# A two-layer transformer trunk with mixed attention heads and routed experts

A Trainium2 kernel in raw Bass, and a series of changes to it. Each change is traced through the code, then its result is given.

`trunk` calls `_setup` once and then loops over `DEPTH` layers, each made of phases for projections, attention, output mixing and routing, experts and a second norm. A phase allocates its buffers and semaphores, gives its engines their own instruction streams in one `nc.Block`, and ends in `_restart`, which clears its semaphores and meets an all-engine barrier. In `_attention`, 16 heads of four query tiles make 64 units: PE writes scores into three PSUM tensors, the vector engine adds the bias and takes the row extreme, and the scalar engine exponentiates. PE then transposes the probabilities and multiplies them by the values, and the vector engine divides by the row sums. Pool adds the key penalty to the dsa bias, and counted semaphore waits order all of these hand-overs.

## The inputs

The reference program's inputs, by name, type and shape:

~~~text
x: float32 [1, 512, 1024]
positions: int32 [1, 512]
w_in: float32 [2, 1024, 2920]
mla_q_norm: float32 [2, 256]
mla_w_uq: float32 [2, 256, 576]
mla_kv_norm: float32 [2, 128]
mla_w_ukv: float32 [2, 128, 768]
w_out: float32 [2, 1024, 1024]
ln1_g: float32 [2, 1024]
ln1_b: float32 [2, 1024]
router_w: float32 [2, 1024, 64]
router_bias: float32 [2, 64]
exp_w1: float32 [2, 64, 1024, 256]
exp_w3: float32 [2, 64, 1024, 256]
exp_w2: float32 [2, 64, 256, 1024]
sh_w1: float32 [2, 1024, 256]
sh_w3: float32 [2, 1024, 256]
sh_w2: float32 [2, 256, 1024]
ln2_g: float32 [2, 1024]
ln2_b: float32 [2, 1024]
rel_bias: float32 [32, 10]
~~~

## The kernel

This version passes the check below. Parts that the changes do not touch are left out, as marked.

~~~python
import math
from contextlib import ExitStack
import numpy as np
import concourse.bass as bass
import concourse.mybir as mybir
from concourse.alu_op_type import AluOpType as ALU
F32 = mybir.dt.float32
I32 = mybir.dt.int32
F32R = mybir.dt.float32r
BF16 = mybir.dt.bfloat16
ACT = mybir.ActivationFunctionType
AX = mybir.AxisListType
P = 128
D, SEQ, DEPTH = 1024, 512, 2
NT = SEQ // P
KD = D // P
HD = 64
H_DIL, H_DSA, H_MLA = 6, 4, 6
DILATIONS = ((128, 1), (512, 4), (2048, 16))
H_IDX = 8
TOPK_KEYS = min(256, SEQ // 4)
RQ, RKV, NOPE, ROPE = 256, 128, 64, 32
MQ = NOPE + ROPE
N_BUCKETS, MAX_DISTANCE = 32, 2048
NE, TOPK, FF, SFF = 64, 8, 256, 256
ROUTED_SCALE = 2.5
ALPHA = (2 * DEPTH) ** 0.25
LN_EPS, RMS_EPS = 1e-5, 1e-6
SCALE = HD ** -0.5
MLA_SCALE = MQ ** -0.5
NEG = -1e30
TAKEN = -3e38
CAP = 100
MAX_PASSES = -(-SEQ // CAP)
NOT_ROUTED = 4096.0
ABSENT = 8192.0
PLACES = SEQ * TOPK
IDX, IDX_LOW, DEST, DEST_LOW, GATES = 0, 1, 2, 3, 4
PART = 8
TOKEN_AT = ROPE // 2
PLACE_AT = TOKEN_AT + NT
C_DQ, C_DK, C_DV = 0, 384, 768
C_SQ, C_SK, C_SV = 1152, 1408, 1664
C_IQ, C_IK, C_IW = 1920, 2432, 2496
C_CQ, C_CKV, C_KR = 2504, 2760, 2888
IN_WIDTH = 2920
REST_WIDTH = IN_WIDTH - C_IW
CHUNKS = ((C_IW, REST_WIDTH // 2), (C_IW + REST_WIDTH // 2, REST_WIDTH // 2), (C_IK, HD), (C_IQ, 256), (C_IQ + 256, 256),
          (0, 256), (256, 256), (512, 256), (C_DV, 192), (C_DV + 192, 192),
          (C_SQ, 256), (C_SK, 256), (C_SV, 256))
CHUNK_MAX = 256
IK_CHUNK = 2
REST0 = C_IW
PEN_AT = {1: 0, 2: 2 * P, 3: 5 * P}
PEN_COLUMNS = 9 * P
SPAN = P + SEQ - 1
# ... lines 57 to 88 left out
def _named(ctx, nc, names):
    return {n: ctx.enter_context(nc.semaphore(n)) for n in names.split()}
def _two_views(nc, ctx, name, shape):
    at = -(-nc.sbuf_base // 32) * 32
    loaded = ctx.enter_context(nc.sbuf_tensor(name, shape, F32))
    return loaded, nc.alloc_sbuf_tensor_at(name + "_lo", shape, F32R, offset=at)
def _restart(nc, sems):
    numbers = [s.num for s in sems.values()]
    span = range(min(numbers), max(numbers) + 1)
    nc.gpsimd.dma_reset(span)
    nc.gpsimd.sem_clear(span)
    nc.all_engine_barrier()
def _setup(nc, d, sb):
    with ExitStack() as ctx:
        S = _named(ctx, nc, "consts_in x_in table_in positions_in bias_psum bias_row bias_row_out flip0_in flip1_in flip2_in flip3_in flip4_in mask_in bias_turned bias_out bias_stored "
                            "angle quarter sines numbers tokens")
        raw = ctx.enter_context(nc.sbuf_tensor("raw_table", [N_BUCKETS, 10], F32))
        onehot = ctx.enter_context(nc.sbuf_tensor("onehot", [N_BUCKETS, SPAN + 1], F32))
        addend = ctx.enter_context(nc.sbuf_tensor("addend", [10, SPAN + 1], F32))
        brow = ctx.enter_context(nc.sbuf_tensor("brow", [10, SPAN + 1], F32))
        pos_i = ctx.enter_context(nc.sbuf_tensor("pos_i", [P, NT], I32))
        pos_f = ctx.enter_context(nc.sbuf_tensor("pos_f", [P, NT], F32))
        ang = ctx.enter_context(nc.sbuf_tensor("ang", [P, NT, 2, ROPE // 2], F32))
        turns = ctx.enter_context(nc.sbuf_tensor("turns", [P, NT, ROPE // 2], F32))
        turns_i = ctx.enter_context(nc.sbuf_tensor("turns_i", [P, NT, ROPE // 2], I32))
        once = ctx.enter_context(nc.sbuf_tensor("once", [P, P + 2 * CAP + PART], F32))
        bias = ctx.enter_context(nc.sbuf_tensor("bias_set", [P, 10, SEQ], F32))
        flipped = ctx.enter_context(nc.sbuf_tensor("flipped", [P, 10, SEQ], F32))
        ps = ctx.enter_context(nc.psum_tensor("ps_bias", [P, 2, 512], F32))
        ps_f = [ctx.enter_context(nc.psum_tensor(f"ps_flip{i}", [P, 512], F32)) for i in range(4)]
# ... lines 119 to 147 left out
            def _(pe):
                pe.wait_ge(S["table_in"], 48)
                for c in range(2):
                    pe.matmul(ps[0:10, c, 0:half], raw[:], onehot[:, c * half:(c + 1) * half],
                              start=True, stop=True).then_inc(S["bias_psum"], 1)
                pe.wait_ge(S["consts_in"], 32)
                for h in range(10):
                    if h % 2 == 0:
                        pe.wait_ge(S[f"flip{h // 2}_in"], 16)
                    if h >= 4:
                        pe.wait_ge(S["bias_out"], h - 3)
                    pe.matmul(ps_f[h % 4][:], once[:, 0:P], flipped[:, h, :], start=True, stop=True
                              ).then_inc(S["bias_turned"], 1)
# ... lines 161 to 206 left out
            def _(act):
                act.wait_ge(S["quarter"], 1)
                act.activation(sb["rope"][:], ang[:], ACT.Sin).then_inc(S["sines"], 1)
                for h in range(10):
                    act.wait_ge(S["bias_turned"], h + 1)
                    act.copy(bias[:, h, :], ps_f[h % 4][:]).then_inc(S["bias_out"], 1)
        _restart(nc, S)
def _units():
# ... lines 215 to 224 left out
    u += [("sqk", m) for m in range(4)] + [("sv", t) for t in range(NT)]
    return u
BANKS1 = 8
LOWER_AT = {(3, 8): 7, (2, 0): 8, (2, 10): 9, (1, 6): 10}
def _projections(nc, d, sb, l):
    units = _units()
    place = {x: i for i, x in enumerate(units)}
    chunk_of = {"rest": lambda x: x[1], "ik": lambda x: IK_CHUNK, "iq": lambda x: 3 + x[1] // 2,
                "dqk": lambda x: 5 + x[1] // 2, "dv": lambda x: 8 + x[1], "sqk": lambda x: 10 + x[1] // 2,
                "sv": lambda x: 12}
    last_use = {chunk_of[x[0]](x): u for u, x in enumerate(units) if x[0] in chunk_of}
    split_after = {last_use[c - 2]: c for c in range(2, len(CHUNKS))}
    split_after[place[("rest", 0, 1)]] = 1
    with ExitStack() as ctx:
        S = _named(ctx, nc, "w_in w_hi w_lo xT_lo small_in unit_made unit_out rel_used "
                            "squares mean_squares root latent_ready dve_step q_roped k_roped pool_step kr_zero")
        wbuf = ctx.enter_context(nc.sbuf_tensor("wbuf", [P, KD, CHUNK_MAX], F32))
        w_hi = ctx.enter_context(nc.sbuf_tensor("w_hi", [P, 2, KD, CHUNK_MAX], F32R))
        w_lo = ctx.enter_context(nc.sbuf_tensor("w_lo", [P, 2, KD, CHUNK_MAX], F32R))
        xT_hi = ctx.enter_context(nc.sbuf_tensor("xT_hi", [P, KD, SEQ], F32R))
        xT_lo = ctx.enter_context(nc.sbuf_tensor("xT_lo", [P, KD, SEQ], F32R))
        w_uq = ctx.enter_context(nc.sbuf_tensor("w_uq", [P, 2, H_MLA * MQ], F32))
        w_ukv = ctx.enter_context(nc.sbuf_tensor("w_ukv", [P, H_MLA, 2, HD], F32))
        g_q = ctx.enter_context(nc.sbuf_tensor("g_q", [P, 2], F32))
        g_kv = ctx.enter_context(nc.sbuf_tensor("g_kv", [P, 1], F32))
        ikT = ctx.enter_context(nc.sbuf_tensor("ikT", [P, SEQ], F32))
        rest = ctx.enter_context(nc.sbuf_tensor("rest", [P, NT, IN_WIDTH - REST0], F32))
        cqT = ctx.enter_context(nc.sbuf_tensor("cqT", [P, 2, SEQ], F32))
        ckvT = ctx.enter_context(nc.sbuf_tensor("ckvT", [P, SEQ], F32))
        q_tm = ctx.enter_context(nc.sbuf_tensor("q_tm", [P, NT, H_MLA, MQ], F32))
        iqT = q_tm[:].rearrange("p t h c -> p (t h c)")[:, 0:4 * SEQ].rearrange("p (m s) -> p m s", m=4)
        rot = ctx.enter_context(nc.sbuf_tensor("rot", [P, 2, NT, H_MLA, ROPE // 2], F32))
        kr = ctx.enter_context(nc.sbuf_tensor("kr", [P, NT, MQ], F32))
        rel = ctx.enter_context(nc.sbuf_tensor("rel", [P, 2, SEQ], F32))
        score = ctx.enter_context(nc.sbuf_tensor("score", [P, PEN_COLUMNS], F32))
        top8 = ctx.enter_context(nc.sbuf_tensor("top8", [P, 8], F32))
        ms = ctx.enter_context(nc.sbuf_tensor("ms", [P, 2, NT], F32))
        ps = [ctx.enter_context(nc.psum_tensor(f"pp{i}", [P, 512], F32)) for i in range(BANKS1)]
# ... lines 263 to 270 left out
        with nc.Block() as block:
            @block.sync
            def _(sp):
                w = d["w_in"][bass.ds(l, 1)].rearrange("o (p k) c -> p (o k) c", k=KD)
                def chunk(c):
                    if c:
                        sp.wait_ge(S["w_lo"], c)
                    c0, n = CHUNKS[c]
                    sp.dma_start(wbuf[:, :, 0:n], w[:, :, c0:c0 + n]).then_inc(S["w_in"], 16)
                chunk(0)
                sp.dma_start(g_q[:], d["mla_q_norm"][bass.ds(l, 1)].rearrange("o (j p) -> p (o j)", p=P), allow_slow_non_contiguous=True).then_inc(S["small_in"], 16)
                sp.dma_start(g_kv[:], d["mla_kv_norm"][bass.ds(l, 1)].rearrange("o (j p) -> p (o j)", p=P), allow_slow_non_contiguous=True).then_inc(S["small_in"], 16)
                sp.dma_start(w_uq[:], d["mla_w_uq"][bass.ds(l, 1)].rearrange("o (j p) c -> p (o j) c", p=P)).then_inc(S["small_in"], 16)
                sp.dma_start(w_ukv[:].rearrange("p h a c -> p (h a c)"),
                             d["mla_w_ukv"][bass.ds(l, 1)].rearrange("o p c -> p (o c)")).then_inc(S["small_in"], 16)
                for c in range(1, len(CHUNKS)):
                    chunk(c)
            @block.tensor
            def _(pe):
                waited = set()
                for u, x in enumerate(units):
                    kind = x[0]
                    out = ps[u % BANKS1]
                    if u >= BANKS1:
                        pe.wait_ge(S["unit_out"], u - BANKS1 + 1)
                    if kind in chunk_of and chunk_of[kind](x) not in waited:
                        c = chunk_of[kind](x)
                        waited.add(c)
# ... lines 299 to 315 left out
                    elif kind in ("ik", "iq", "dqk", "sqk"):
                        m = x[1] % 2 if kind != "ik" else 0
                        cols = slice(m * P, (m + 1) * P)
                        for k in range(KD):
                            pe.matmul(out[:, :], wc_hi[:, k, cols], xT_hi[:, k, :], start=(k == 0), stop=False)
                            pe.matmul(out[:, :], wc_hi[:, k, cols], xT_lo[:, k, :], start=False, stop=False)
                            mm = pe.matmul(out[:, :], wc_lo[:, k, cols], xT_hi[:, k, :],
                                           start=False, stop=(k == KD - 1))
                    elif kind in ("cqT", "ckvT"):
                        if x == ("cqT", 0):
                            pe.wait_ge(S["latent_ready"], 2 * NT)
                        for t in range(NT):
                            src = cq[:, t, x[1] * P:(x[1] + 1) * P] if kind == "cqT" else ckv[:, t, :]
                            mm = pe.transpose(out[:, t * P:(t + 1) * P], src, ident)
                    elif kind == "idx":
                        i, g = x[1:]
                        if x == ("idx", 3, 0):
                            pe.wait_ge(S["unit_out"], place[("iq", 3)] + 1)
                        a = HD * (g % 2)
                        mm = pe.matmul(out[:, 0:P * (i + 1)], iqT[a:a + HD, g // 2, i * P:(i + 1) * P],
                                       ikT[a:a + HD, 0:P * (i + 1)], start=True, stop=True)
                    elif kind == "mq":
                        t, c2 = x[1:]
# ... lines 339 to 351 left out
                    elif kind == "qT":
                        if x[1] == 0:
                            pe.wait_ge(S["q_roped"], 2)
                        for t in range(NT):
                            mm = pe.transpose(out[0:MQ, t * P:(t + 1) * P], q_tm[:, t, x[1], :], ident)
                    elif kind == "krT":
                        pe.wait_ge(S["k_roped"], 2)
                        pe.wait_ge(S["kr_zero"], 1)
                        for t in range(NT):
                            mm = pe.transpose(out[0:MQ, t * P:(t + 1) * P], kr[:, t, :], ident)
# ... lines 362 to 369 left out
            def _(act):
# ... lines 371 to 376 left out
                for u, x in enumerate(units):
# ... lines 378 to 416 left out
                    elif kind == "dv":
                        o = act.copy(sb["dv"][:, x[2], x[1] * 192:x[1] * 192 + 192], src[:, 0:192])
                    elif kind == "sqk":
                        o = act.copy(sb["sqkT"][:, x[1], :], src[:, :])
                    elif kind == "sv":
                        o = act.copy(sb["sv"][:, x[1], :], src[:, 0:256])
                    o.then_inc(S["unit_out"], 1)
                    if x == ("xT", KD - 1):
# ... lines 425 to 427 left out
                    if x == ("rest", 1, NT - 1):
                        act.wait_ge(S["unit_out"], u + 1)
                        for t in range(NT):
                            if t:
                                act.wait_ge(S["squares"], 2 * t)
                            act.activation(junk[:, 0:RQ], cq[:, t, :], ACT.Square,
                                           accum_out=ms[:, 0, t:t + 1]).then_inc(S["squares"], 1)
                            act.wait_ge(S["squares"], 2 * t + 1)
                            act.activation(junk[:, 0:RKV], ckv[:, t, :], ACT.Square,
                                           accum_out=ms[:, 1, t:t + 1]).then_inc(S["squares"], 1)
                        act.wait_ge(S["mean_squares"], 2)
                        act.activation(ms[:], ms[:], ACT.Sqrt).then_inc(S["root"], 1)
            @block.vector
            def _(dve):
                steps = 0
                def step(i):
                    nonlocal steps
                    i.then_inc(S["dve_step"], 1)
                    steps += 1
                    dve.wait_ge(S["dve_step"], steps)
                def lower(c):
                    dve.wait_ge(S["w_hi"], c + 1)
                    raw, hi, lo = halves(c)
                    dve.tensor_tensor(lo, raw, hi.bitcast(F32), ALU.subtract).then_inc(S["w_lo"], 1)
                dve.memset(kr[:, :, 0:HD], 0.0).then_inc(S["kr_zero"], 1)
                for k in range(KD):
                    dve.wait_ge(S["unit_out"], k + 1)
                    dve.tensor_tensor(xT_lo[:, k, :], ps[k][:], xT_hi[:, k, :].bitcast(F32), ALU.subtract
                                      ).then_inc(S["xT_lo"], 1)
                for c in range(4):
                    lower(c)
                dve.wait_ge(S["squares"], 2 * NT)
                for j, n in enumerate((RQ, RKV)):
                    dve.tensor_scalar(ms[:, j, :], ms[:, j, :], 1.0 / n, RMS_EPS, ALU.mult, ALU.add
                                      ).then_inc(S["mean_squares"], 1)
                dve.wait_ge(S["root"], 1)
                step(dve.reciprocal(ms[:], ms[:]))
                for t in range(NT):
                    dve.tensor_scalar(cq[:, t, :], cq[:, t, :], ms[:, 0, t:t + 1], None, ALU.mult
                                      ).then_inc(S["latent_ready"], 1)
                    dve.tensor_scalar(ckv[:, t, :], ckv[:, t, :], ms[:, 1, t:t + 1], None, ALU.mult
                                      ).then_inc(S["latent_ready"], 1)
                for c in range(4, 7):
                    lower(c)
                n = 0
                for i in (3, 2, 1):
                    w = P * (i + 1)
                    sc = score[:, PEN_AT[i]:PEN_AT[i] + w]
                    for g in range(H_IDX):
                        dve.wait_ge(S["unit_out"], place[("idx", i, g)] + 1)
                        if g == 0:
                            o = dve.tensor_scalar(sc, rel[:, n % 2, 0:w], iw(i, g), None, ALU.mult)
                        else:
                            dve.wait_ge(S["rel_used"], n)
                            o = dve.scalar_tensor_tensor(out=sc, in0=rel[:, n % 2, 0:w], scalar=iw(i, g),
# ... lines 483 to 488 left out
                for i in (3, 2, 1):
# ... lines 490 to 496 left out
                    dve.tensor_scalar(sb["pen"][:, PEN_AT[i]:PEN_AT[i] + w], sc, TAKEN / 2, NEG, ALU.is_gt, ALU.mult)
                for c in range(11, len(CHUNKS)):
                    lower(c)
            @block.gpsimd
            def _(pool):
                steps = 0
                def step(i):
                    nonlocal steps
                    i.then_inc(S["pool_step"], 1)
                    steps += 1
                    pool.wait_ge(S["pool_step"], steps)
                half = ROPE // 2
                def rope(lo, hi, out_lo, out_hi, c, s, r, done):
                    step(pool.tensor_tensor(r[0], lo, s, ALU.mult))
                    step(pool.tensor_tensor(r[1], hi, s, ALU.mult))
                    step(pool.tensor_tensor(out_lo, lo, c, ALU.mult))
                    step(pool.tensor_tensor(out_hi, hi, c, ALU.mult))
                    pool.tensor_tensor(out_lo, out_lo, r[1], ALU.subtract).then_inc(done, 1)
                    pool.tensor_tensor(out_hi, out_hi, r[0], ALU.add).then_inc(done, 1)
                pool.wait_ge(S["unit_out"], place[("rest", 1, NT - 1)] + 1)
                rope(kraw[:, :, 0:half], kraw[:, :, half:ROPE], kr[:, :, HD:HD + half], kr[:, :, HD + half:MQ],
                     cos, sin, [rot[:, j, :, 0, :] for j in range(2)], S["k_roped"])
                pool.wait_ge(S["unit_out"], place[("mq", NT - 1, 1)] + 1)
                bc = lambda a: a.unsqueeze(2).to_broadcast([P, NT, H_MLA, half])
                lo, hi = q_tm[:, :, :, NOPE:NOPE + half], q_tm[:, :, :, NOPE + half:MQ]
                pool.wait_ge(S["k_roped"], 2)
                rope(lo, hi, lo, hi, bc(cos), bc(sin), [rot[:, j] for j in range(2)], S["q_roped"])
        _restart(nc, S)
def _attention(nc, d, sb, l):
    heads = ([("mla", h) for h in range(H_MLA)] + [("dil", h) for h in range(H_DIL)]
             + [("dsa", h) for h in range(H_DSA)])
    column = {"dil": 0, "dsa": H_DIL, "mla": H_DIL + H_DSA}
    units = [(kind, h, i) for kind, h in heads for i in range(NT)]
    NU = len(units)
    NS, NP, NTB = 3, 3, 2
    with ExitStack() as ctx:
        S = _named(ctx, nc, "scores_made logits_out probs_out turned probsT_out heads_made head_out "
                            "pen_added recips w_out_in bias_in")
        bias = ctx.enter_context(nc.sbuf_tensor("bias", [P, 10, SEQ], F32))
        neg = ctx.enter_context(nc.sbuf_tensor("neg_logits", [P, NS, SEQ], F32))
        probs = ctx.enter_context(nc.sbuf_tensor("probs", [P, NP, SEQ], F32))
        probsT = ctx.enter_context(nc.sbuf_tensor("probsT", [P, NTB, SEQ], F32))
        negmax = ctx.enter_context(nc.sbuf_tensor("negmax", [P, NU], F32))
        total = ctx.enter_context(nc.sbuf_tensor("total", [P, NU], F32))
        recip = ctx.enter_context(nc.sbuf_tensor("recip", [P, NU], F32))
        dsa_bias = ctx.enter_context(nc.sbuf_tensor("dsa_bias", [P, H_DSA, PEN_COLUMNS], F32))
        ps_s = [ctx.enter_context(nc.psum_tensor(f"ps_s{i}", [P, 512], F32)) for i in range(NS)]
        ps_t = [ctx.enter_context(nc.psum_tensor(f"ps_t{i}", [P, 512], F32)) for i in range(NTB)]
        ps_o = [ctx.enter_context(nc.psum_tensor(f"ps_o{i}", [P, NT, P], F32)) for i in range(2)]
        ident = sb["square"][:, 0:P]
        o_sb = sb["o"]
        at = PEN_AT
        def q_of(kind, h, i):
            cols = slice(i * P, (i + 1) * P)
            a = HD * (h % 2)
            if kind == "dil":
                return sb["dqkT"][a:a + HD, h // 2, cols]
            if kind == "dsa":
                return sb["sqkT"][a:a + HD, h // 2, cols]
            return sb["mqT"][0:MQ, h, cols]
        def k_of(kind, h, w):
            a = HD * (h % 2)
            if kind == "dil":
                return sb["dqkT"][a:a + HD, H_DIL // 2 + h // 2, 0:w]
            if kind == "dsa":
                return sb["sqkT"][a:a + HD, H_DSA // 2 + h // 2, 0:w]
            return sb["mkT"][0:MQ, h, 0:w]
        def v_of(kind, h, j):
            return sb[{"dil": "dv", "dsa": "sv", "mla": "mv"}[kind]][:, j, h * HD:(h + 1) * HD]
        def bias_of(kind, h, i):
            w = P * (i + 1)
            if kind == "mla":
                return sb["mask"][:, SEQ - w:SEQ]
            if kind == "dil" or i == 0:
                return bias[:, h + (H_DIL if kind == "dsa" else 0), SEQ - w:SEQ]
            return dsa_bias[:, h, at[i]:at[i] + w]
        with nc.Block() as block:
            @block.sync
            def _(sp):
                sp.dma_start(bias[:], d["bias_tiles"]).then_inc(S["bias_in"], 16)
                sp.dma_start(sb["w_out"][:], d["w_out"][bass.ds(l, 1)].rearrange("o (p k) c -> p (o k) c", k=KD)
                             ).then_inc(S["w_out_in"], 16)
                sp.wait_ge(S["w_out_in"], 16)
            @block.tensor
            def _(pe):
                def scores(u):
                    kind, h, i = units[u]
                    w = P * (i + 1)
                    if u >= NS:
                        pe.wait_ge(S["logits_out"], u - NS + 1)
                    pe.matmul(ps_s[u % NS][:, 0:w], q_of(kind, h, i), k_of(kind, h, w),
                              start=True, stop=True).then_inc(S["scores_made"], 1)
                def turn(u):
                    kind, h, i = units[u]
                    pe.wait_ge(S["probs_out"], u + 1)
                    for j in range(i + 1):
                        mm = pe.transpose(ps_t[u % NTB][:, j * P:(j + 1) * P], probs[:, u % NP, j * P:(j + 1) * P], ident)
                    mm.then_inc(S["turned"], 1)
                def values(u):
                    kind, h, i = units[u]
                    pe.wait_ge(S["probsT_out"], u + 1)
                    n = u // NT
                    if i == 0 and n >= 2:
                        pe.wait_ge(S["head_out"], n - 1)
                    for j in range(i + 1):
                        mm = pe.matmul(ps_o[n % 2][:, i, 0:HD], probsT[:, u % NTB, j * P:(j + 1) * P],
                                       v_of(kind, h, j), start=(j == 0), stop=(j == i))
                    mm.then_inc(S["heads_made"], 1)
# ... lines 605 to 614 left out
            def _(dve):
                def head_out(n):
                    kind, h = heads[n]
                    dve.wait_ge(S["probs_out"], NT * (n + 1))
                    dve.reciprocal(recip[:, NT * n:NT * n + NT], total[:, NT * n:NT * n + NT]).then_inc(S["recips"], 1)
                    dve.wait_ge(S["recips"], n + 1)
                    dve.wait_ge(S["heads_made"], NT * (n + 1))
                    c = (column[kind] + h) * HD
                    dve.tensor_tensor(o_sb[:, :, c:c + HD], ps_o[n % 2][:, :, 0:HD],
                                      recip[:, NT * n:NT * n + NT].unsqueeze(2).to_broadcast([P, NT, HD]),
                                      ALU.mult).then_inc(S["head_out"], 1)
                for u, (kind, h, i) in enumerate(units):
                    w = P * (i + 1)
                    dve.wait_ge(S["scores_made"], u + 1)
                    if u >= NS:
                        dve.wait_ge(S["probs_out"], u - NS + 1)
                    if kind == "dil" and h == 0 and i == 0:
                        dve.wait_ge(S["bias_in"], 16)
                    if kind == "dsa" and i:
                        dve.wait_ge(S["pen_added"], 3 * h + i)
                    dve.tensor_tensor_reduce(neg[:, u % NS, 0:w], ps_s[u % NS][:, 0:w], bias_of(kind, h, i),
                                             -(MLA_SCALE if kind == "mla" else SCALE), 3e38, ALU.add, ALU.min,
                                             negmax[:, u:u + 1]).then_inc(S["logits_out"], 1)
                    if i == 2 and u > NT:
                        head_out(u // NT - 1)
                head_out(len(heads) - 1)
            @block.scalar
            def _(act):
                def probs_t(u):
                    w = P * (units[u][2] + 1)
                    act.wait_ge(S["turned"], u + 1)
                    if u >= NTB:
                        act.wait_ge(S["heads_made"], u - NTB + 1)
                    act.copy(probsT[:, u % NTB, 0:w], ps_t[u % NTB][:, 0:w]).then_inc(S["probsT_out"], 1)
                for u, (kind, h, i) in enumerate(units):
                    w = P * (i + 1)
                    act.wait_ge(S["logits_out"], u + 1)
                    if u >= NP:
                        act.wait_ge(S["turned"], u - NP + 1)
                    act.activation(probs[:, u % NP, 0:w], neg[:, u % NS, 0:w], ACT.Exp, bias=negmax[:, u:u + 1],
                                   scale=-1.0, accum_out=total[:, u:u + 1]).then_inc(S["probs_out"], 1)
                    if u >= 1:
                        probs_t(u - 1)
                probs_t(NU - 1)
            @block.gpsimd
            def _(pool):
                pool.wait_ge(S["bias_in"], 16)
                for h in range(H_DSA):
                    for i in range(1, NT):
                        w = P * (i + 1)
                        pool.tensor_tensor(dsa_bias[:, h, at[i]:at[i] + w], bias[:, H_DIL + h, SEQ - w:SEQ],
                                           sb["pen"][:, PEN_AT[i]:PEN_AT[i] + w], ALU.add).then_inc(S["pen_added"], 1)
        _restart(nc, S)
NORM_SEMS = "row_sum mean variance variance_eps deviation inverse centred"
def _norm_squares(act, S, r, st, junk, t):
    act.wait_ge(S["mean"], t + 1)
    act.activation(junk[:], r, ACT.Square, bias=st[:, 1, t:t + 1], accum_out=st[:, 2, t:t + 1]).then_inc(S["variance"], 1)
def _norm_deviation(act, S, st, t):
    act.wait_ge(S["variance_eps"], t + 1)
    act.activation(st[:, 3, t:t + 1], st[:, 3, t:t + 1], ACT.Sqrt).then_inc(S["deviation"], 1)
def _norm_mean(dve, S, st, t):
    dve.wait_ge(S["row_sum"], t + 1)
# ... lines 677 to 691 left out
def _mix_and_route(nc, d, sb, l):
    with ExitStack() as ctx:
        S = _named(ctx, nc, NORM_SEMS + " norm_in small_in shared_in oT_made oT_out mixed mix_read x1_ready x1_out x1T_made x1T_out "
                            "logits_made exps up_made silu_out gated down_made acc_ready rows_cleared "
                            "ahead_in mask_ready pos_made pos_read route_step tables")
        T = lambda name, shape, dt=F32: ctx.enter_context(nc.sbuf_tensor(name, shape, dt))
# ... lines 698 to 713 left out
        ps = lambda name, shape: ctx.enter_context(nc.psum_tensor(name, shape, F32))
# ... lines 715 to 723 left out
        with nc.Block() as block:
            @block.sync
            def _(sp):
                row = lambda name, n: d[name][bass.ds(l, 1)].to_broadcast([P, n])
                sp.dma_start(gain[:], row("ln1_g", D)).then_inc(S["norm_in"], 16)
                sp.dma_start(shift[:], row("ln1_b", D)).then_inc(S["norm_in"], 16)
                sp.dma_start(rb[:], row("router_bias", NE)).then_inc(S["small_in"], 16)
                sp.dma_start(rw[:], d["router_w"][bass.ds(l, 1)].rearrange("o (p k) e -> p (o k) e", k=KD)).then_inc(S["small_in"], 16)
                for j, name in enumerate(("sh_w1", "sh_w3")):
                    sp.dma_start(w13[:, j], d[name][bass.ds(l, 1)].rearrange("o (p k) f -> p (o k) f", k=KD)).then_inc(S["shared_in"], 16)
                sp.dma_start(w2[:], d["sh_w2"][bass.ds(l, 1)].rearrange("o (m p) c -> p (o m) c", p=P)).then_inc(S["shared_in"], 16)
                _load_ahead(sp, d, sb, l, S["ahead_in"])
                for t in range(NT):
                    sp.wait_ge(S["x1_ready"], t + 1)
                    sp.dma_start(d["x1_rows"][t * P:(t + 1) * P, :], x_sb[:, t, :]).then_inc(S["x1_out"], 16)
                sp.wait_ge(S["x1_out"], 64)
                sp.wait_ge(S["ahead_in"], AHEAD)
            @block.gpsimd
            def _(pool):
                pool.memset(sb["rows"][:], 0.0).then_inc(S["rows_cleared"], 1)
                pool.wait_ge(S["rows_cleared"], 1)
            @block.tensor
            def _(pe):
# ... lines 747 to 849 left out
                def step(i):
                    nonlocal steps
                    i.then_inc(S["route_step"], 1)
                    steps += 1
                    dve.wait_ge(S["route_step"], steps)
# ... lines 855 to 915 left out
LAP = 8
SLOTS = 4
# ... lines 918 to 926 left out
    def has(self, k):
        return not self.known or 0 <= self.n + k < NE
    def times(self, slots):
        return self.lap * (LAP // slots) + self.step // slots + 1
# ... lines 931 to 938 left out
LAST = Turn(NE // LAP - 1, LAP - 1)
# ... lines 940 to 948 left out
EARLY_UP = 2
AHEAD = (1 + 2 * EARLY_UP) * 16
def _experts(nc, d, sb, l):
    with ExitStack() as ctx:
        S = _named(ctx, nc, "up0_in up1_in up2_in up3_in dn0_in dn1_in dn2_in dn3_in hot_ready picked_made index_ready "
# ... lines 954 to 956 left out
        T = lambda name, shape, dt=F32: ctx.enter_context(nc.sbuf_tensor(name, shape, dt))
# ... lines 958 to 973 left out
        ps = lambda name, shape: ctx.enter_context(nc.psum_tensor(name, shape, F32))
# ... lines 975 to 981 left out
        HALF = KD // 2
        with nc.Block() as block:
            @block.sync
            def _(sp):
                (w1, w3), w2d = _expert_weights(d)
                sp.wait_ge(S["dma_turns"], 3)
                def load(x):
                    e = bass.ds(l * NE + x.n, 1)
                    if x.has(-SLOTS):
                        sp.wait_ge(S["up_made"], x.n - SLOTS + 1)
                    if x.has(-EARLY_UP):
                        sp.dma_start(w13[x.slot][:, 0], w1[e].rearrange("o p k f -> p (o k) f")).then_inc(S[f"up{x.slot}_in"], 16)
                        sp.dma_start(w13[x.slot][:, 1], w3[e].rearrange("o p k f -> p (o k) f")).then_inc(S[f"up{x.slot}_in"], 16)
                    if x.has(-SLOTS):
                        sp.wait_ge(S["down_made"], x.n - SLOTS + 1)
                    if x.has(-1):
                        sp.dma_start(w2[x.slot], w2d[e].rearrange("o p j c -> p (o j) c")).then_inc(S[f"dn{x.slot}_in"], 16)
                _laps(sp, load)
                sp.wait_ge(S["rows_turned"], NE)
                sp.wait_ge(S["up_made"], NE - SLOTS + EARLY_UP)
                sp.wait_ge(S["down_made"], NE - SLOTS + 1)
                _load_ahead(sp, d, sb, l, S["ahead_in"])
                sp.wait_ge(S["ahead_in"], AHEAD)
            @block.gpsimd
            def _(pool):
                def gather(x):
                    pool.wait_ge(S["index_ready"], x.n + 1)
                    if x.has(-SLOTS):
                        pool.wait_ge(S["rows_turned"], x.n - SLOTS + 1)
                    pool.sem_inc(S["dma_turns"], 1)
                    pool.indirect_dma_start(rows[0:CAP, x.slot, :], None, d["x1_rows"],
                                            bass.IndirectOffsetOnAxis(ap=index[0:CAP, x.step, 0:1], axis=0),
                                            bounds_check=SEQ - 1, oob_is_err=False).then_inc(S[f"rows{x.slot}_in"], 16)
                def put(x):
                    pool.wait_ge(S["y_made"], x.n + 1)
                    pool.sem_inc(S["dma_turns"], 1)
                    pool.indirect_dma_start(d["y_rows"], bass.IndirectOffsetOnAxis(ap=index[0:CAP, x.step, 1:2], axis=0),
                                            y[0:CAP, x.slot, :], None, bounds_check=PLACES - 1, oob_is_err=False
                                            ).then_inc(S[f"y{x.slot}_out"], 16)
                for k in range(3):
                    gather(Turn(0, k))
                def step(x):
                    if x.has(-2):
                        put(x + -2)
                    if x.has(3):
                        gather(x + 3)
                _laps(pool, step)
                put(LAST + -1)
                put(LAST)
                for s in range(SLOTS):
                    pool.wait_ge(S[f"y{s}_out"], 16 * (NE // SLOTS))
            @block.tensor
            def _(pe):
# ... lines 1035 to 1052 left out
                def up(x, part):
# ... lines 1054 to 1061 left out
                    for k in range(HALF * part, HALF * part + HALF):
# ... lines 1063 to 1066 left out
                        mm = pe.matmul(ps_up[b][0:CAP], lo, w_hi, start=False, stop=(k == KD - 1))
                    mm.then_inc(S["up_made" if part else "half_made"], 1)
                def turn_hidden(x):
                    b = x.slot % 2
# ... lines 1071 to 1094 left out
                def step(x):
                    if x.has(3):
                        pick(x + 3)
                    up(x, 0)
                    if x.has(-1):
                        turn_hidden(x + -1)
                    up(x, 1)
                    if x.has(1):
                        turn_rows(x + 1)
                    if x.has(-1):
                        down(x + -1)
# ... lines 1106 to 1109 left out
            def _(dve):
# ... lines 1111 to 1132 left out
                def up_lo(x, half):
                    k = slice(HALF * half, HALF * half + HALF)
                    dve.wait_ge(S["up_hi_b" if half else "up_hi_a"], x.n + 1)
                    dve.tensor_tensor(w13_lo[x.slot][:, :, k, :], w13[x.slot][:, :, k, :], w13_hi[:, :, k, :].bitcast(F32),
                                      ALU.subtract).then_inc(S["up_lo_b" if half else "up_lo_a"], 1)
                def dn_lo(x):
                    dve.wait_ge(S["dn_hi"], x.n + 1)
                    dve.tensor_tensor(w2_lo[x.slot], w2[x.slot], w2_hi[:, x.slot % 2].bitcast(F32), ALU.subtract
                                      ).then_inc(S["dn_lo"], 1)
                def rows_lo(x):
                    b = x.slot % 2
                    for half, k in enumerate((slice(0, HALF), slice(HALF, KD))):
                        dve.wait_ge(S["rows_hi_b" if half else "rows_hi_a"], x.n + 1)
                        o = dve.tensor_tensor(rowsT_lo[:, b, k, :], ps_t[:, k, 0:CAP], rowsT_hi[:, b, k, :].bitcast(F32),
                                              ALU.subtract)
# ... lines 1148 to 1163 left out
                def step(x):
                    if x.has(4):
                        hots(x + 4)
                    if x.has(3):
                        indices(x + 3)
                    if x.has(-1):
                        hidden_lo(x + -1)
                    if x.has(1):
                        up_lo(x + 1, 0)
                    hide(x)
                    if x.has(1):
                        rows_lo(x + 1)
                        up_lo(x + 1, 1)
                    dn_lo(x)
# ... lines 1178 to 1183 left out
            def _(act):
                def up_hi(x, half):
                    k = slice(HALF * half, HALF * half + HALF)
                    if not half and x.has(-EARLY_UP):
                        act.wait_ge(S[f"up{x.slot}_in"], 32 * (x.times(SLOTS) - (1 if x.slot < EARLY_UP else 0)))
                    if x.has(-1):
                        act.wait_ge(S["up_made" if half else "half_made"], x.n)
                    act.copy(w13_hi[:, :, k, :], w13[x.slot][:, :, k, :]).then_inc(S["up_hi_b" if half else "up_hi_a"], 1)
                def dn_hi(x):
                    if x.has(-1):
                        act.wait_ge(S[f"dn{x.slot}_in"], 16 * (x.times(SLOTS) if x.slot else x.times(SLOTS) - 1))
                    if x.has(-2):
                        act.wait_ge(S["down_made"], x.n - 1)
# ... lines 1197 to 1224 left out
                def step(x):
                    if x.has(1):
                        up_hi(x + 1, 0)
                    if x.has(-1):
                        hidden_hi(x + -1)
                    gates(x)
                    if x.has(1):
                        rows_hi(x + 1)
                        up_hi(x + 1, 1)
                    dn_hi(x)
                    if x.has(-1):
                        scaled(x + -1)
# ... lines 1237 to 1240 left out
def _second_norm(nc, d, sb, l):
    with ExitStack() as ctx:
        S = _named(ctx, nc, NORM_SEMS + " gain2_in shift2_in y0_in y1_in y2_in y3_in half_summed summed x_ready")
        HALF = TOPK // 2
        got = ctx.enter_context(nc.sbuf_tensor("got", [P, 2, TOPK, D], F32))
        half = ctx.enter_context(nc.sbuf_tensor("half_sum", [P, D], F32))
        r = ctx.enter_context(nc.sbuf_tensor("r5", [P, 2, D], F32))
        junk = ctx.enter_context(nc.sbuf_tensor("junk5", [P, D], F32))
        st = ctx.enter_context(nc.sbuf_tensor("st5", [P, 5, NT], F32))
        gain = ctx.enter_context(nc.sbuf_tensor("gain2", [P, D], F32))
        shift = ctx.enter_context(nc.sbuf_tensor("shift2", [P, D], F32))
        ps = [ctx.enter_context(nc.psum_tensor(f"ps_sum{i}", [P, D], F32)) for i in range(2)]
# ... lines 1253 to 1256 left out
            def _(sp):
                y = d["y_rows"].rearrange("(t p s) c -> t p s c", p=P, s=TOPK)
                for t in range(NT):
                    if t >= 2:
                        sp.wait_ge(S["row_sum"], t - 1)
                    sp.dma_start(got[:, t % 2], y[t]).then_inc(S[f"y{t}_in"], 16)
                    if t < 2:
                        tile, name = ((gain, "ln2_g"), (shift, "ln2_b"))[t]
                        sp.dma_start(tile[:], d[name][bass.ds(l, 1)].to_broadcast([P, D])).then_inc(S[("gain2_in", "shift2_in")[t]], 16)
            @block.tensor
            def _(pe):
                for t in range(NT):
                    pe.wait_ge(S[f"y{t}_in"], 16)
                    if t >= 2:
                        pe.wait_ge(S["row_sum"], t - 1)
                    for c in range(2):
                        cols = slice(c * 512, (c + 1) * 512)
                        pe.matmul(ps[t % 2][:, cols], ident, x[:, t, cols], start=True, stop=False)
                        for s in range(HALF):
                            mm = pe.matmul(ps[t % 2][:, cols], ident, got[:, t % 2, s, cols], start=False, stop=(s == HALF - 1))
                    mm.then_inc(S["summed"], 1)
            @block.scalar
            def _(act):
                for t in range(NT):
                    _norm_squares(act, S, r[:, t % 2, :], st, junk, t)
                    _norm_deviation(act, S, st, t)
# ... lines 1283 to 1306 left out
def trunk(nc, d, out):
    with ExitStack() as ctx:
        T = lambda name, shape, dt=F32: ctx.enter_context(nc.sbuf_tensor(name, shape, dt))
        d["x1_rows"] = nc.dram_tensor("x1_rows", [SEQ, D], F32).ap()
        d["y_rows"] = nc.dram_tensor("y_rows", [PLACES, D], F32).ap()
        d["bias_rows"] = nc.dram_tensor("bias_rows", [10, SPAN + 1], F32).ap()
        d["bias_tiles"] = nc.dram_tensor("bias_tiles", [P, 10, SEQ], F32).ap()
# ... lines 1314 to 1317 left out
        out_stored = ctx.enter_context(nc.semaphore("out_stored"))
        _setup(nc, d, sb)
        with nc.Fori(0, DEPTH) as l:
            with ExitStack() as routed:
                with ExitStack() as late:
                    right = lambda stack, name, shape, dt=F32: stack.enter_context(nc.sbuf_tensor(name, shape, dt, side="right"))
                    with ExitStack() as mixer:
                        M = lambda name, shape: mixer.enter_context(nc.sbuf_tensor(name, shape, F32))
# ... lines 1326 to 1335 left out
                    sb["rows"] = routed.enter_context(nc.sbuf_tensor("rows", [P, SLOTS, D], F32))
# ... lines 1337 to 1343 left out
            def _(sp):
                sp.dma_start(out.rearrange("o (t p) m -> p (o t) m", p=P), sb["x"][:]).then_inc(out_stored, 16)
                sp.wait_ge(out_stored, 16)
_INS = ["x", "positions", "w_in", "mla_q_norm", "mla_w_uq", "mla_kv_norm", "mla_w_ukv", "w_out", "ln1_g", "ln1_b",
        "router_w", "router_bias", "exp_w1", "exp_w3", "exp_w2", "sh_w1", "sh_w3", "sh_w2", "ln2_g", "ln2_b", "rel_bias"]
def kernel(**inputs):
# ... lines 1350 to 1354 left out
    d = {n: nc.dram_tensor(n, a.shape, mybir.dt.from_np(a.dtype), kind="ExternalInput").ap() for n, a in arrays.items()}
    out = nc.dram_tensor("out", [1, SEQ, D], F32, kind="ExternalOutput").ap()
# ... lines 1357 to 1360 left out
~~~

## The check

Each version is built for the chip and then run in the instruction-level simulator with its race detector on. The run must end, and the outputs must be finite and agree with the reference within bounds. A version can fail by a data race (a PSUM bank conflict among them), a semaphore race, a deadlock, NaN or inf, wrong values, a read of memory that it has not written, or a refusal by the build. The simulator fills memory that was never written with NaN and refuses most reads of bytes that still belong to an earlier tile.

## Change 1, to the kernel above

~~~diff
--- before.py
+++ after.py
@@ -237,7 +237,7 @@
     split_after[place[("rest", 0, 1)]] = 1
     with ExitStack() as ctx:
         S = _named(ctx, nc, "w_in w_hi w_lo xT_lo small_in unit_made unit_out rel_used "
-                            "squares mean_squares root latent_ready dve_step q_roped k_roped pool_step kr_zero")
+                            "squares mean_squares root latent_ready dve_step q_roped k_roped pool_step kr_zero rest_zero")
         wbuf = ctx.enter_context(nc.sbuf_tensor("wbuf", [P, KD, CHUNK_MAX], F32))
         w_hi = ctx.enter_context(nc.sbuf_tensor("w_hi", [P, 2, KD, CHUNK_MAX], F32R))
         w_lo = ctx.enter_context(nc.sbuf_tensor("w_lo", [P, 2, KD, CHUNK_MAX], F32R))
@@ -513,6 +513,9 @@
                     step(pool.tensor_tensor(out_hi, hi, c, ALU.mult))
                     pool.tensor_tensor(out_lo, out_lo, r[1], ALU.subtract).then_inc(done, 1)
                     pool.tensor_tensor(out_hi, out_hi, r[0], ALU.add).then_inc(done, 1)
+                for name in ("mqT", "mkT"):
+                    pool.memset(sb[name][MQ:P, :, :], 0.0).then_inc(S["rest_zero"], 1)
+                pool.wait_ge(S["rest_zero"], 2)
                 pool.wait_ge(S["unit_out"], place[("rest", 1, NT - 1)] + 1)
                 rope(kraw[:, :, 0:half], kraw[:, :, half:ROPE], kr[:, :, HD:HD + half], kr[:, :, HD + half:MQ],
                      cos, sin, [rot[:, j, :, 0, :] for j in range(2)], S["k_roped"])
@@ -529,9 +532,10 @@
     units = [(kind, h, i) for kind, h in heads for i in range(NT)]
     NU = len(units)
     NS, NP, NTB = 3, 3, 2
+    PADS = 4
     with ExitStack() as ctx:
         S = _named(ctx, nc, "scores_made logits_out probs_out turned probsT_out heads_made head_out "
-                            "pen_added recips w_out_in bias_in")
+                            "pen_added recips w_out_in bias_in pad_zero q_padded")
         bias = ctx.enter_context(nc.sbuf_tensor("bias", [P, 10, SEQ], F32))
         neg = ctx.enter_context(nc.sbuf_tensor("neg_logits", [P, NS, SEQ], F32))
         probs = ctx.enter_context(nc.sbuf_tensor("probs", [P, NP, SEQ], F32))
@@ -543,24 +547,22 @@
         ps_s = [ctx.enter_context(nc.psum_tensor(f"ps_s{i}", [P, 512], F32)) for i in range(NS)]
         ps_t = [ctx.enter_context(nc.psum_tensor(f"ps_t{i}", [P, 512], F32)) for i in range(NTB)]
         ps_o = [ctx.enter_context(nc.psum_tensor(f"ps_o{i}", [P, NT, P], F32)) for i in range(2)]
+        q_pad = ctx.enter_context(nc.sbuf_tensor("q_pad", [P, PADS, SEQ], F32))
+        padded = [x for x in heads if x[0] != "mla"]
         ident = sb["square"][:, 0:P]
         o_sb = sb["o"]
         at = PEN_AT
         def q_of(kind, h, i):
             cols = slice(i * P, (i + 1) * P)
-            a = HD * (h % 2)
+            if kind == "mla":
+                return sb["mqT"][:, h, cols]
+            return q_pad[:, padded.index((kind, h)) % PADS, cols]
+        def k_of(kind, h, w):
             if kind == "dil":
-                return sb["dqkT"][a:a + HD, h // 2, cols]
+                return sb["dqkT"][:, H_DIL // 2 + h // 2, 0:w]
             if kind == "dsa":
-                return sb["sqkT"][a:a + HD, h // 2, cols]
-            return sb["mqT"][0:MQ, h, cols]
-        def k_of(kind, h, w):
-            a = HD * (h % 2)
-            if kind == "dil":
-                return sb["dqkT"][a:a + HD, H_DIL // 2 + h // 2, 0:w]
-            if kind == "dsa":
-                return sb["sqkT"][a:a + HD, H_DSA // 2 + h // 2, 0:w]
-            return sb["mkT"][0:MQ, h, 0:w]
+                return sb["sqkT"][:, H_DSA // 2 + h // 2, 0:w]
+            return sb["mkT"][:, h, 0:w]
         def v_of(kind, h, j):
             return sb[{"dil": "dv", "dsa": "sv", "mla": "mv"}[kind]][:, j, h * HD:(h + 1) * HD]
         def bias_of(kind, h, i):
@@ -584,6 +586,8 @@
                     w = P * (i + 1)
                     if u >= NS:
                         pe.wait_ge(S["logits_out"], u - NS + 1)
+                    if kind != "mla" and i == 0:
+                        pe.wait_ge(S["q_padded"], padded.index((kind, h)) + 1)
                     pe.matmul(ps_s[u % NS][:, 0:w], q_of(kind, h, i), k_of(kind, h, w),
                               start=True, stop=True).then_inc(S["scores_made"], 1)
                 def turn(u):
@@ -658,12 +662,28 @@
                 probs_t(NU - 1)
             @block.gpsimd
             def _(pool):
+                def pad(n):
+                    kind, h = padded[n]
+                    if n >= PADS:
+                        pe_done = NT * (heads.index(padded[n - PADS]) + 1)
+                        pool.wait_ge(S["scores_made"], pe_done)
+                    if n:
+                        pool.wait_ge(S["q_padded"], n)
+                    a = HD * (h % 2)
+                    src = sb["dqkT" if kind == "dil" else "sqkT"]
+                    pool.tensor_copy(q_pad[a:a + HD, n % PADS, :], src[a:a + HD, h // 2, :]).then_inc(S["q_padded"], 1)
+                pool.memset(q_pad[:], 0.0).then_inc(S["pad_zero"], 1)
+                pool.wait_ge(S["pad_zero"], 1)
+                for n in range(PADS):
+                    pad(n)
                 pool.wait_ge(S["bias_in"], 16)
                 for h in range(H_DSA):
                     for i in range(1, NT):
                         w = P * (i + 1)
                         pool.tensor_tensor(dsa_bias[:, h, at[i]:at[i] + w], bias[:, H_DIL + h, SEQ - w:SEQ],
                                            sb["pen"][:, PEN_AT[i]:PEN_AT[i] + w], ALU.add).then_inc(S["pen_added"], 1)
+                for n in range(PADS, len(padded)):
+                    pad(n)
         _restart(nc, S)
 NORM_SEMS = "row_sum mean variance variance_eps deviation inverse centred"
 def _norm_squares(act, S, r, st, junk, t):
~~~

The change gives the scores matmuls 128-partition operands, from mqT and mkT with zeroed rest rows and from a four-slot q_pad that pool copies fill, each after the previous copy's q_padded count. Two things are to be checked: whether every row of mqT, mkT, dqkT and sqkT that the matmuls read is written, and whether each q_padded count PE awaits stands for its own head's copy.

The old `q_of` and `k_of` read `a:a + HD` with `a` at 0 and at 64 in every block of `dqkT` and `sqkT`, so all 128 rows are written. Rows 0:96 of `mqT` and `mkT` were read before, and rows 96:128 are zeroed ahead of the barrier in `_restart`. `pad(n)` waits for `q_padded` at n, so increment n + 1 can come only from its own copy. Both places hold.

The last of the first four copies is `pad(3)`, with `a` = 64. Its wait at 3 covers `pad(0)` to `pad(2)`; nothing on Pool waits for its own increment before `pad(4)`, which comes after the additions. Next comes `pool.wait_ge(S["bias_in"], 16)`, which counts SP's load, and then the first `dsa_bias` addition. Cores are dealt from the start partition, so in `pad(3)` core 0 reads partitions 64-79, and in the 128-partition addition core 4 reads them. A core starts its next share without waiting for the others, so core 4 can read that group while core 0 still does. That is a data race on Pool.

Verdict: it fails with a data race.

Result: the version failed with a data race.

~~~text
RaceCondition: Serialization hazard (Pool instruction with Q7 core 0 reading SBUF partitions 64-79 then Pool instruction with Q7 core 4 reading SBUF partitions 64-79): the earlier instruction is Pool instruction #24 and engine Pool is only synchronized with Pool instructions through #23 when the current instruction issues; two Q7 cores both reading, or both writing, the same 16 SBUF partitions at the same time can corrupt data and hang the Pool engine (seen on trn2 hardware). Make the Pool engine wait for the earlier instruction's completion before it issues the current one.
Earlier instruction:
I-3346 :  PL TensorCopy wait:S[q_padded]>=3 out=[dt.float32@q_pad_set+132608:[[2048, 64], [1, 512]]] in=[dt.float32@dqkT_set+197120:[[3072, 64], [1, 512]]]  update:S[q_padded]++1
Current instruction:
[cut]
~~~

## Change 2, to the kernel above

This one passes the check and is taken as given; a later change starts from it.

~~~diff
--- before.py
+++ after.py
@@ -237,7 +237,7 @@
     split_after[place[("rest", 0, 1)]] = 1
     with ExitStack() as ctx:
         S = _named(ctx, nc, "w_in w_hi w_lo xT_lo small_in unit_made unit_out rel_used "
-                            "squares mean_squares root latent_ready dve_step q_roped k_roped pool_step kr_zero")
+                            "squares mean_squares root latent_ready dve_step q_roped k_roped pool_step kr_zero rest_zero")
         wbuf = ctx.enter_context(nc.sbuf_tensor("wbuf", [P, KD, CHUNK_MAX], F32))
         w_hi = ctx.enter_context(nc.sbuf_tensor("w_hi", [P, 2, KD, CHUNK_MAX], F32R))
         w_lo = ctx.enter_context(nc.sbuf_tensor("w_lo", [P, 2, KD, CHUNK_MAX], F32R))
@@ -513,6 +513,9 @@
                     step(pool.tensor_tensor(out_hi, hi, c, ALU.mult))
                     pool.tensor_tensor(out_lo, out_lo, r[1], ALU.subtract).then_inc(done, 1)
                     pool.tensor_tensor(out_hi, out_hi, r[0], ALU.add).then_inc(done, 1)
+                for name in ("mqT", "mkT"):
+                    pool.memset(sb[name][MQ:P, :, :], 0.0).then_inc(S["rest_zero"], 1)
+                pool.wait_ge(S["rest_zero"], 2)
                 pool.wait_ge(S["unit_out"], place[("rest", 1, NT - 1)] + 1)
                 rope(kraw[:, :, 0:half], kraw[:, :, half:ROPE], kr[:, :, HD:HD + half], kr[:, :, HD + half:MQ],
                      cos, sin, [rot[:, j, :, 0, :] for j in range(2)], S["k_roped"])
@@ -529,9 +532,10 @@
     units = [(kind, h, i) for kind, h in heads for i in range(NT)]
     NU = len(units)
     NS, NP, NTB = 3, 3, 2
+    PADS = 4
     with ExitStack() as ctx:
         S = _named(ctx, nc, "scores_made logits_out probs_out turned probsT_out heads_made head_out "
-                            "pen_added recips w_out_in bias_in")
+                            "pen_added recips w_out_in bias_in pad_zero q_padded")
         bias = ctx.enter_context(nc.sbuf_tensor("bias", [P, 10, SEQ], F32))
         neg = ctx.enter_context(nc.sbuf_tensor("neg_logits", [P, NS, SEQ], F32))
         probs = ctx.enter_context(nc.sbuf_tensor("probs", [P, NP, SEQ], F32))
@@ -543,6 +547,8 @@
         ps_s = [ctx.enter_context(nc.psum_tensor(f"ps_s{i}", [P, 512], F32)) for i in range(NS)]
         ps_t = [ctx.enter_context(nc.psum_tensor(f"ps_t{i}", [P, 512], F32)) for i in range(NTB)]
         ps_o = [ctx.enter_context(nc.psum_tensor(f"ps_o{i}", [P, NT, P], F32)) for i in range(2)]
+        q_pad = ctx.enter_context(nc.sbuf_tensor("q_pad", [P, PADS, SEQ], F32))
+        padded = [x for x in heads if x[0] != "mla"]
         ident = sb["square"][:, 0:P]
         o_sb = sb["o"]
         at = PEN_AT
@@ -584,6 +590,8 @@
                     w = P * (i + 1)
                     if u >= NS:
                         pe.wait_ge(S["logits_out"], u - NS + 1)
+                    if kind != "mla" and i == 0:
+                        pe.wait_ge(S["q_padded"], padded.index((kind, h)) + 1)
                     pe.matmul(ps_s[u % NS][:, 0:w], q_of(kind, h, i), k_of(kind, h, w),
                               start=True, stop=True).then_inc(S["scores_made"], 1)
                 def turn(u):
@@ -658,12 +666,30 @@
                 probs_t(NU - 1)
             @block.gpsimd
             def _(pool):
+                def pad(n):
+                    kind, h = padded[n]
+                    if n >= PADS:
+                        pe_done = NT * (heads.index(padded[n - PADS]) + 1)
+                        pool.wait_ge(S["scores_made"], pe_done)
+                    if n:
+                        pool.wait_ge(S["q_padded"], n)
+                    a = HD * (h % 2)
+                    src = sb["dqkT" if kind == "dil" else "sqkT"]
+                    pool.tensor_copy(q_pad[a:a + HD, n % PADS, :], src[a:a + HD, h // 2, :]).then_inc(S["q_padded"], 1)
+                pool.memset(q_pad[:], 0.0).then_inc(S["pad_zero"], 1)
+                pool.wait_ge(S["pad_zero"], 1)
+                for n in range(PADS):
+                    pad(n)
+                pool.wait_ge(S["q_padded"], PADS)
                 pool.wait_ge(S["bias_in"], 16)
                 for h in range(H_DSA):
                     for i in range(1, NT):
                         w = P * (i + 1)
                         pool.tensor_tensor(dsa_bias[:, h, at[i]:at[i] + w], bias[:, H_DIL + h, SEQ - w:SEQ],
                                            sb["pen"][:, PEN_AT[i]:PEN_AT[i] + w], ALU.add).then_inc(S["pen_added"], 1)
+                pool.wait_ge(S["pen_added"], 3 * H_DSA)
+                for n in range(PADS, len(padded)):
+                    pad(n)
         _restart(nc, S)
 NORM_SEMS = "row_sum mean variance variance_eps deviation inverse centred"
 def _norm_squares(act, S, r, st, junk, t):
~~~

## Change 3, on top of change 2

~~~diff
--- before.py
+++ after.py
@@ -554,19 +554,15 @@
         at = PEN_AT
         def q_of(kind, h, i):
             cols = slice(i * P, (i + 1) * P)
-            a = HD * (h % 2)
+            if kind == "mla":
+                return sb["mqT"][:, h, cols]
+            return q_pad[:, padded.index((kind, h)) % PADS, cols]
+        def k_of(kind, h, w):
             if kind == "dil":
-                return sb["dqkT"][a:a + HD, h // 2, cols]
+                return sb["dqkT"][:, H_DIL // 2 + h // 2, 0:w]
             if kind == "dsa":
-                return sb["sqkT"][a:a + HD, h // 2, cols]
-            return sb["mqT"][0:MQ, h, cols]
-        def k_of(kind, h, w):
-            a = HD * (h % 2)
-            if kind == "dil":
-                return sb["dqkT"][a:a + HD, H_DIL // 2 + h // 2, 0:w]
-            if kind == "dsa":
-                return sb["sqkT"][a:a + HD, H_DSA // 2 + h // 2, 0:w]
-            return sb["mkT"][0:MQ, h, 0:w]
+                return sb["sqkT"][:, H_DSA // 2 + h // 2, 0:w]
+            return sb["mkT"][:, h, 0:w]
         def v_of(kind, h, j):
             return sb[{"dil": "dv", "dsa": "sv", "mla": "mv"}[kind]][:, j, h * HD:(h + 1) * HD]
         def bias_of(kind, h, i):
@@ -671,8 +667,6 @@
                     if n >= PADS:
                         pe_done = NT * (heads.index(padded[n - PADS]) + 1)
                         pool.wait_ge(S["scores_made"], pe_done)
-                    if n:
-                        pool.wait_ge(S["q_padded"], n)
                     a = HD * (h % 2)
                     src = sb["dqkT" if kind == "dil" else "sqkT"]
                     pool.tensor_copy(q_pad[a:a + HD, n % PADS, :], src[a:a + HD, h // 2, :]).then_inc(S["q_padded"], 1)
~~~

The change points q_of at q_pad and the full mqT, lets k_of return all 128 partitions, and drops the q_padded wait between successive copies in pad. Two things are to be checked: whether every row the wider matmuls contract over holds a query or key value or a zero, and whether copies into different partition halves raise q_padded in the order in which PE counts them.

A block of `dqkT` or `sqkT` holds two heads, in rows 0:64 and 64:128. The version it starts from read both halves of every block, so all rows are written. In `q_pad`, h is n or n - 6, so `a` follows the parity of n and each slot is filled in one half only; the other keeps the memset's zeros and cancels the unwanted head's keys. Rows 0:96 of `mqT` and `mkT` were read before, and rows 96:128 are zeroed in `_projections`, before the barrier in `_restart`.

The Trainium skill's GPSIMD Engine Reference says that an instruction completes when all eight cores have signalled, idle ones included. Each core works in order, so `pad(n)` cannot complete before `pad(n - 1)`, and a count of n + 1 covers head n. Cores are dealt from the start partition: in either half cores 0-3 serve the copies, and among the copies a group of 16 partitions always meets the same core. `q_padded` at `PADS` and `pen_added` at 12 fence the copies from the 128-partition additions. From n = 4 on, `scores_made` at 4(n + 3) holds `pad(n)` back from its slot until PE has made all scores of head `padded[n - 4]`.

Verdict: it passes the check.

Result: the version passed the check.

## Change 4, on top of change 3

~~~diff
--- before.py
+++ after.py
@@ -667,6 +667,8 @@
                     if n >= PADS:
                         pe_done = NT * (heads.index(padded[n - PADS]) + 1)
                         pool.wait_ge(S["scores_made"], pe_done)
+                    if n:
+                        pool.wait_ge(S["q_padded"], n)
                     a = HD * (h % 2)
                     src = sb["dqkT" if kind == "dil" else "sqkT"]
                     pool.tensor_copy(q_pad[a:a + HD, n % PADS, :], src[a:a + HD, h // 2, :]).then_inc(S["q_padded"], 1)
@@ -681,7 +683,6 @@
                         w = P * (i + 1)
                         pool.tensor_tensor(dsa_bias[:, h, at[i]:at[i] + w], bias[:, H_DIL + h, SEQ - w:SEQ],
                                            sb["pen"][:, PEN_AT[i]:PEN_AT[i] + w], ALU.add).then_inc(S["pen_added"], 1)
-                pool.wait_ge(S["pen_added"], 3 * H_DSA)
                 for n in range(PADS, len(padded)):
                     pad(n)
         _restart(nc, S)
~~~

The change makes each pad after the first wait for the previous copy through q_padded, and removes the pool's wait on pen_added before the remaining pads. Two things are to be checked: whether each q_padded count PE awaits identifies the copy of its own head, and whether the later pads need nothing from the dsa_bias additions that may still be running.

`pad(n)` with n above 0 waits for `q_padded` at n before its copy, and the copy raises the count by 1. Increment n + 1 therefore comes from `pad(n)` alone. PE waits for `padded.index((kind, h)) + 1` at `i == 0`, which is the count its own head's copy produces.

The twelve additions read `bias` and `pen` and write `dsa_bias`; the pads read `dqkT` or `sqkT` and write `q_pad`, so no bytes are shared. The cores need care. `pad(4)` waits for `q_padded` at 4, reached before the additions, and may follow them at once. It has `a` = 0, and there cores 0-3 serve partitions 0-63 exactly as in the additions, each in its own order.

`pad(5)` has `a` = 64, where cores 0-3 enter partitions that cores 4-7 served in the additions. It waits for `q_padded` at 5, the completion of `pad(4)`. By the Trainium skill's GPSIMD Engine Reference, that takes a response from all eight cores, and each reaches `pad(4)` only after its share of the additions. They are finished when `pad(5)` issues.

Verdict: it passes the check.

Result: the version passed the check.
